# A change to a kernel

A Trainium2 kernel in Tile for eight cores. Each change is traced through the code before it is run; then its result is given, and at the end why.

## The reference

~~~python
import math
import jax, jax.numpy as jnp
from jax import lax
import numpy as np
D_MODEL = 2048
BATCH = 1
SEQ = 1024
DEPTH = 1
CHUNK = 64
HEAD_DIM = 64
N_HEADS = 16
N_KV_HEADS = 2
GROUP = N_HEADS // N_KV_HEADS
ATTN_WIDTH = N_HEADS * HEAD_DIM
KV_WIDTH = N_KV_HEADS * HEAD_DIM
WINDOW = 128
WINDOW_CHUNKS = WINDOW // CHUNK
BAND = WINDOW_CHUNKS * CHUNK
N_BUCKETS = 32
MAX_DISTANCE = 128
CONV_WIDTH = D_MODEL // 2
CONV_K = 3
D_MIX = ATTN_WIDTH + CONV_WIDTH
SPLIT_SIZES = (ATTN_WIDTH, KV_WIDTH, KV_WIDTH, ATTN_WIDTH,
               CONV_WIDTH, CONV_WIDTH, CONV_WIDTH, CONV_WIDTH)
SPLIT_POINTS = tuple(int(s) for s in np.cumsum(SPLIT_SIZES)[:-1])
IN_COLS = int(sum(SPLIT_SIZES))
EPS = 1e-6
NEG = -1e30
kernel_name = "hymba_swa_sink_shortconv_t5bias"
def rmsnorm(x, w):
    xf = x.astype(jnp.float32)
    y = xf * lax.rsqrt(jnp.mean(xf * xf, axis=-1, keepdims=True) + EPS)
    return (y * w.astype(jnp.float32)).astype(x.dtype)
def t5_bucket(rel):
    n = -rel
    half = N_BUCKETS // 2
    ret = (n < 0).astype(np.int32) * half
    n = np.abs(n)
    max_exact = half // 2
    nf = np.maximum(n, 1).astype(np.float32)
    large = max_exact + (np.log(nf / max_exact) / math.log(MAX_DISTANCE / max_exact)
                         * (half - max_exact)).astype(np.int32)
    large = np.minimum(large, half - 1)
    return ret + np.where(n < max_exact, n, large).astype(np.int32)
def band_bias(rel_bias):
    i = np.arange(CHUNK)[:, None]
    j = np.arange(BAND)[None, :]
    rel = j - (WINDOW_CHUNKS - 1) * CHUNK - i
    bucket = jnp.asarray(t5_bucket(rel))
    b = jnp.take(rel_bias.astype(jnp.float32), bucket, axis=0)
    return jnp.transpose(b, (2, 0, 1)).reshape(N_KV_HEADS, GROUP, CHUNK, BAND)
def make_band(t):
    parts = []
    for s in reversed(range(WINDOW_CHUNKS)):
        if s == 0:
            parts.append(t)
        else:
            pad = [(0, 0)] * t.ndim
            pad[1] = (s, 0)
            parts.append(jnp.pad(t, pad)[:, :-s])
    return jnp.concatenate(parts, axis=2)
def swa_sink_attention(q, k, v, sinks, rel_bias):
    b_, s_, _ = q.shape
    nc = s_ // CHUNK
    q = q.reshape(b_, nc, CHUNK, N_KV_HEADS, GROUP, HEAD_DIM)
    kb = make_band(k.reshape(b_, nc, CHUNK, N_KV_HEADS, HEAD_DIM))
    vb = make_band(v.reshape(b_, nc, CHUNK, N_KV_HEADS, HEAD_DIM))
    logits = jnp.einsum('bnqkgd,bnskd->bnkgqs', q, kb).astype(jnp.float32)
    logits = logits * (1.0 / math.sqrt(HEAD_DIM)) + band_bias(rel_bias)[None, None]
    key_back = (WINDOW_CHUNKS - 1) - jnp.arange(BAND) // CHUNK
    valid = jnp.arange(nc)[:, None] >= key_back[None, :]
    logits = jnp.where(valid[None, :, None, None, None, :], logits, NEG)
    sink = sinks.astype(jnp.float32).reshape(1, 1, N_KV_HEADS, GROUP, 1, 1)
    m = jnp.maximum(jnp.max(logits, axis=-1, keepdims=True), sink)
    p = jnp.exp(logits - m)
    denom = jnp.sum(p, axis=-1, keepdims=True) + jnp.exp(sink - m)
    p = (p / denom).astype(vb.dtype)
    o = jnp.einsum('bnkgqs,bnskd->bnqkgd', p, vb)
    return o.reshape(b_, s_, ATTN_WIDTH)
def short_gated_conv(h, c_gate, b_gate, conv_w, conv_b):
    u = c_gate * h
    up = jnp.pad(u, ((0, 0), (CONV_K - 1, 0), (0, 0)))
    s_ = u.shape[1]
    y = conv_b
    for t in range(CONV_K):
        y = y + conv_w[t] * up[:, t:t + s_]
    return b_gate * y
def setup_float32(seed: int = 0) -> dict:
    key = jax.random.key(0)
    ks = jax.random.split(key, 9)
    f32 = jnp.float32
    x = jax.random.normal(ks[0], (BATCH, SEQ, D_MODEL), f32)
    norm_w = 1.0 + 0.02 * jax.random.normal(ks[1], (DEPTH, D_MODEL), f32)
    w_in = jax.random.normal(ks[2], (DEPTH, D_MODEL, IN_COLS), f32) * D_MODEL ** -0.5
    sinks = jax.random.normal(ks[3], (DEPTH, N_HEADS), f32)
    conv_w = jax.random.normal(ks[4], (DEPTH, CONV_K, CONV_WIDTH), f32) * CONV_K ** -0.5
    conv_b = 0.01 * jax.random.normal(ks[5], (DEPTH, CONV_WIDTH), f32)
    w_out = jax.random.normal(ks[6], (DEPTH, D_MIX, D_MODEL), f32) * D_MIX ** -0.5
    rel_bias = 0.5 * jax.random.normal(ks[7], (N_BUCKETS, N_HEADS), f32)
    final_norm_w = 1.0 + 0.02 * jax.random.normal(ks[8], (D_MODEL,), f32)
    return {"x": x, "norm_w": norm_w, "w_in": w_in, "sinks": sinks,
            "conv_w": conv_w, "conv_b": conv_b, "w_out": w_out,
            "rel_bias": rel_bias, "final_norm_w": final_norm_w}
def reference_float32(x, norm_w, w_in, sinks, conv_w, conv_b, w_out, rel_bias, final_norm_w):
    for l in range(DEPTH):
        hn = rmsnorm(x, norm_w[l])
        proj = jnp.einsum('bsd,de->bse', hn, w_in[l])
        q, k, v, g_attn, h, c_gate, b_gate, g_conv = jnp.split(proj, SPLIT_POINTS, axis=-1)
        attn = swa_sink_attention(q, k, v, sinks[l], rel_bias)
        conv = short_gated_conv(h, c_gate, b_gate, conv_w[l], conv_b[l])
        mixed = jnp.concatenate([attn * jax.nn.silu(g_attn),
                                 conv * jax.nn.silu(g_conv)], axis=-1)
        x = x + jnp.einsum('bse,ed->bsd', mixed, w_out[l])
    return rmsnorm(x, final_norm_w)
_drawn_inputs = setup_float32
def setup_float32(seed=0):
    import zlib
    import numpy as np
    out = dict(_drawn_inputs(seed))
    spreads = {}
    factors = {'norm_w': 3.449, 'sinks': 64.0, 'conv_b': 61.587, 'final_norm_w': 8.186, 'rel_bias': 5.706}
    for name, (base, spread) in spreads.items():
        noise = np.random.default_rng([zlib.crc32(name.encode()), seed]).standard_normal(out[name].shape)
        drawn = base * np.exp(spread * noise) if base else spread * noise
        out[name] = __import__('jax').numpy.asarray(drawn.astype(out[name].dtype))
    for name, factor in factors.items():
        out[name] = (out[name] * factor).astype(out[name].dtype)
    return out
def setup_inputs():
    return {k: jnp.asarray(v).astype(jnp.bfloat16) for k, v in setup_float32(0).items()}
def reference(**inputs):
    out = reference_float32(**{k: v.astype(jnp.float32) for k, v in inputs.items()})
    return jax.tree.map(lambda v: v.astype(jnp.bfloat16), out)
~~~

## The kernel

This version passes the check below. Lines that stand in the diff are not repeated here, as marked.

~~~python
import math
import numpy as np
import concourse.bass as bass
# ... lines 4 to 9 stand in the diff
ACTF = mybir.ActivationFunctionType
AX = mybir.AxisListType
D = 2048
KT = 16
HALO = 64
TOK = 512
EPS = 1e-6
NEG8 = -8e30
def input_shard_spec():
    q = ("core_b", "hbm")
    return {
        "w_out": (None, None, q),
        "sinks": (None, q),
        "conv_w": (None, None, q),
        "conv_b": (None, q),
        "rel_bias": (None, q),
        "final_norm_w": (q,),
    }
def _onehot():
    rel = np.arange(192) - 127
    n = -rel
    half, me = 16, 8
    ret = (n < 0).astype(np.int32) * half
    n = np.abs(n)
    nf = np.maximum(n, 1).astype(np.float32)
    large = me + (np.log(nf / me) / math.log(128 / me) * (half - me)).astype(np.int32)
    large = np.minimum(large, half - 1)
    b = ret + np.where(n < me, n, large).astype(np.int32)
# ... lines 38 to 103 stand in the diff
        nc.sync.dma_start(
# ... lines 105 to 236 stand in the diff
            nc.vector.tensor_reduce(mx[:], S[:], axis=AX.X, op=ALU.max)
            mm = wk.tile([128, 2, 2], F32, name="mm")
            nc.vector.scalar_tensor_tensor(
                mm[:], mx[:], 0.125, sinkf[:].unsqueeze(1).to_broadcast([128, 2, 2]), op0=ALU.mult, op1=ALU.max
            )
            nm = wk.tile([128, 2, 2], F32, name="nm")
            nc.vector.tensor_scalar(nm[:], mm[:], -1.0, None, op0=ALU.mult)
# ... lines 244 to 352 stand in the diff
~~~

## The check

Each version is built for the chip and then run in the instruction-level simulator with its race detector on. The run must end, and the outputs must be finite and agree with the reference within bounds. A version can fail by a data race, a semaphore race, a deadlock, NaN or inf, wrong values, a read of memory that it has not written, or a refusal by the build. The simulator fills memory that was never written with NaN and refuses most reads of bytes that still belong to an earlier tile. Tile gives a tile its slot at its first write; tiles of one tag take their slots in the order in which the code first writes them, while other ready work may be reordered; a deadlock over slots is found when the kernel is built.

## Change 1, to the kernel above

~~~diff
--- before.py
+++ after.py
@@ -4,6 +4,8 @@
 import concourse.tile as tile
 from concourse import mybir
 from concourse.masks import make_identity
+from concourse.libnrt import PhysicalAddress, get_dma_mask_from_physical, logical_to_physical_core_id
+from concourse.kernels.custom_comms.operand import DstId, remote_transfer
 BF = mybir.dt.bfloat16
 F32 = mybir.dt.float32
 ALU = mybir.AluOpType
@@ -38,66 +40,171 @@
     e = np.zeros((32, 192), np.float32)
     e[b, np.arange(192)] = 8.0
     return e
+HALF_GROUP = 4
+ENGINES = 16
+def _routes(parity):
+    phys = [logical_to_physical_core_id(lg, parity, trn_type="TRN2") for lg in range(128)]
+    table = {}
+    for lg, ps in enumerate(phys):
+        chip = lg - lg % 8
+        rank = lg % 8
+        first = chip + rank - rank % 4
+        taken, group = 0, []
+        for r in range(first, first + 4):
+            pd = phys[r]
+            free = get_dma_mask_from_physical(ps, pd) & ~taken
+            eng = [e for e in range(ENGINES) if free >> e & 1][:4]
+            assert len(eng) == 4
+            m = sum(1 << e for e in eng)
+            taken |= m
+            group.append((pd, m))
+        root = phys[chip]
+        table[ps] = (rank, group, (root, get_dma_mask_from_physical(ps, root)))
+    return table
 def kernel(tc, ins, outs):
     nc = tc.nc
     x, w_in = ins["x"], ins["w_in"]
     out = outs[0]
-    pid_sp = nc.sync.partition_id()
-    half_sp, cq_sp = pid_sp // 4, pid_sp % 4
-    pid_act = nc.scalar.partition_id()
-    cq_act = pid_act % 4
-    pid_v = nc.vector.partition_id()
-    half_v, cq_v = pid_v // 4, pid_v % 4
+    ET = mybir.EngineType
+    routes = [_routes(0), _routes(1)]
     with (
         tc.sbuf_pool(name="sb", bufs=1) as sb,
         tc.sbuf_pool(name="wk", bufs=2) as wk,
-        tc.sbuf_pool(name="wts", bufs=7) as wts,
         tc.psum_pool(name="ps", bufs=1) as ps,
         tc.tile_pool(name="dr", bufs=1, space=bass.MemoryType.DRAM) as dr,
+        tc.manual_schedule(engines={ET.PE, ET.SP}),
     ):
-        xT = sb.tile([128, KT, HALO + TOK], BF, name="xT")
-        seg = {"q": 0, "kv": 1024, "g": 1280, "h": 2304, "c": 3328, "b": 4352, "gc": 5376}
-        W = {}
-        for n in seg:
-            W[n] = wts.tile([128, KT, 256], BF, tag="w", name="w_" + n)
-        wv = w_in[0].rearrange("(k p) c -> p k c", p=128)
-        def load_w(n, k0, k1):
-            if n == "kv":
-                src = wv[:, k0:k1, 1024:1280]
-            else:
-                src = wv[:, k0:k1, bass.ds(cq_act * 256 + seg[n], 256)]
-            nc.scalar.dma_start(out=W[n][:, k0:k1, :], in_=src)
-        def load_x(k0, k1):
-            nc.sync.dma_start_transpose(
-                out=xT[:, k0:k1, HALO:],
-                in_=x[0][bass.ds(half_sp * 512, 512), 128 * k0 : 128 * k1],
-            )
+        warm = sb.tile([128, 512], BF, name="warm")
+        nc.vector.memset(warm[:], 0.0)
+        wps = ps.tile([128, 512], F32, tag="b7", name="wps")
+        for _ in range(9):
+            nc.tensor.matmul(wps[:], warm[:, 0:128], warm[:], start=True, stop=True)
         params = sb.tile([24, 128], BF, name="params")
         nc.scalar.dma_start(out=params[0:16, :], in_=ins["norm_w"][0].rearrange("(a b) -> a b", a=16))
         nc.scalar.dma_start(out=params[16:22, :], in_=ins["conv_w"][0].rearrange("t (a b) -> (t a) b", a=2))
         nc.scalar.dma_start(out=params[22:24, :], in_=ins["conv_b"][0].rearrange("(a b) -> a b", a=2))
+        pid_sp = nc.sync.partition_id()
+        half_sp, cq_sp = pid_sp // 4, pid_sp % 4
+        pid_v = nc.vector.partition_id()
+        half_v, cq_v = pid_v // 4, pid_v % 4
+        xT = sb.tile([128, KT, HALO + TOK], BF, name="xT")
+        Wkv = sb.tile([128, KT, 256], BF, tag="wA", name="Wkv")
+        Wq = sb.tile([128, KT, 256], BF, tag="wB", name="Wq")
+        Wg = sb.tile([128, KT, 2, 256], BF, tag="wC", name="Wg")
+        Wc = sb.tile([128, KT, 3, 256], BF, name="Wc")
+        wv = w_in[0].rearrange("(k p) c -> p k c", p=128)
+        w5 = w_in[0][:, 1280:6400].rearrange("(k p) (s c) -> p k s c", p=128, s=5)
+        csl = bass.ds(cq_sp * 256, 256)
         ks = [(0, 1), (1, 2), (2, 4), (4, 8), (8, 12), (12, 16)]
-        for k0, k1 in ks:
-            load_x(k0, k1)
-            for n in ("kv", "q", "g", "gc"):
-                load_w(n, k0, k1)
-        nc.sync.dma_start_transpose(
-            out=xT[:, :, 0:HALO], in_=x[0][bass.ds(half_sp * 448, 64), :]
-        )
-        for n in ("h", "c", "b"):
-            for k0, k1 in ((0, 8), (8, 16)):
-                load_w(n, k0, k1)
+        def load_x(k0, k1):
+            nc.sync.dma_start_transpose(
+                out=xT[:, k0:k1, HALO:], in_=x[0][bass.ds(half_sp * 512, 512), 128 * k0 : 128 * k1]
+            )
+        def load_kv(eng, k0, k1):
+            eng.dma_start(out=Wkv[:, k0:k1, :], in_=wv[:, k0:k1, 1024:1280])
+        load_kv(nc.scalar, 0, 2)
         relb = sb.tile([32, 4], BF, name="relb")
-        nc.sync.dma_start(out=relb[:], in_=ins["rel_bias"][:, :])
+        nc.gpsimd.dma_start(out=relb[:], in_=ins["rel_bias"][:, :])
         eh = nc.inline_tensor(_onehot(), name="t5_onehot")
         eh_sb = sb.tile([32, 192], F32, name="eh_sb")
-        nc.sync.dma_start(out=eh_sb[:], in_=eh[:, :])
+        nc.gpsimd.dma_start(out=eh_sb[:], in_=eh[:, :])
         sink = sb.tile([128, 2], BF, name="sink")
         for h in range(2):
             src = ins["sinks"][0].rearrange("(p h) -> h p", h=2)[h : h + 1, :]
-            nc.sync.dma_start(out=sink[64 * h : 64 * h + 64, :], in_=src.to_broadcast([64, 2]))
-        fw = sb.tile([128, 512], BF, name="fw")
-        nc.sync.dma_start(out=fw[:], in_=ins["final_norm_w"].rearrange("(a b) -> a b", a=1).to_broadcast([128, 512]))
+            nc.gpsimd.dma_start(out=sink[64 * h : 64 * h + 64, :], in_=src.to_broadcast([64, 2]))
+        identf = sb.tile([128, 128], F32, name="identf")
+        make_identity(nc, identf[:])
+        ident = sb.tile([128, 128], BF, name="ident")
+        nc.vector.tensor_copy(ident[:], identf[:])
+        ones = sb.tile([128, 2], F32, name="ones")
+        nc.vector.memset(ones[:], 1.0)
+        mhalf = sb.tile([128, 8], F32, name="mhalf")
+        nc.vector.memset(mhalf[:], -0.5)
+        epsb = sb.tile([128, 1], F32, name="epsb")
+        nc.vector.memset(epsb[:], EPS)
+        flags = sb.tile([128, 4], F32, name="flags")
+        nc.vector.memset(flags[:, 0:1], 0.0)
+        nc.vector.memset(flags[:, 1:2], 1.0)
+        nc.vector.memset(flags[:, 2:3], NEG8)
+        nc.vector.memset(flags[:, 3:4], 0.0)
+        keep = sb.tile([128, 1], F32, name="keep")
+        negm = sb.tile([128, 1], F32, name="negm")
+        pT_ps = ps.tile([128, 24], BF, tag="b7", name="pT_ps")
+        nc.tensor.transpose(pT_ps[:], params[:], ident[0:24, 0:24])
+        pT = sb.tile([128, 24], F32, name="pT")
+        nc.vector.tensor_copy(pT[:], pT_ps[:])
+        for gi, (k0, k1) in enumerate(ks):
+            load_x(k0, k1)
+            if k0 >= 2:
+                load_kv(nc.sync, k0, k1)
+            nc.sync.dma_start(out=Wq[:, k0:k1, :], in_=wv[:, k0:k1, csl])
+            if k1 - k0 == 1:
+                nc.sync.dma_start(out=Wg[:, k0, :, :], in_=w5[:, k0, 0:5:4, csl])
+            else:
+                for s in range(2):
+                    nc.sync.dma_start(out=Wg[:, k0:k1, s, :], in_=w5[:, k0:k1, 4 * s, csl])
+            if gi == 3:
+                nc.sync.dma_start_transpose(out=xT[:, :, 0:HALO], in_=x[0][bass.ds(half_sp * 448, 64), :])
+        relf = sb.tile([32, 4], F32, name="relf")
+        nc.vector.tensor_copy(relf[:], relb[:])
+        nc.vector.tensor_copy(keep[:], flags[:, bass.ds(half_v, 1)])
+        nc.vector.tensor_copy(negm[:], flags[:, bass.ds(half_v + 2, 1)])
+        t_sb = sb.tile([4, 192], BF, name="t_sb")
+        xs0 = sb.tile([128, 2, HALO + TOK], BF, name="xs0")
+        xs = [xs0[:, k] if k < 2 else xT[:, k] for k in range(KT)]
+        acc = sb.tile([128, HALO + TOK], F32, name="acc")
+        wkv = sb.tile([128, KT, 2, 64], BF, name="wkv")
+        P1 = [ps.tile([128, TOK], F32, tag=f"b{i}", name=f"p1_{i}") for i in range(7)]
+        def lhs1(i, k):
+            if i == 0:
+                return wkv[:, k, :, :].rearrange("p a b -> p (a b)")
+            j = (i - 1) % 2
+            if i < 3:
+                return Wq[:, k, 128 * j : 128 * j + 128]
+            return Wg[:, k, (i - 3) // 2, 128 * j : 128 * j + 128]
+        def mm1(i, k):
+            nc.tensor.matmul(P1[i][:], lhs1(i, k), xs[k][:, HALO:], start=(k == 0), stop=(k == KT - 1))
+        for k0, k1 in [(0, 2)] + ks[2:]:
+            nc.vector.tensor_copy(
+                wkv[:, k0:k1, :, :],
+                Wkv[:, k0:k1, :].rearrange("p k (s h c) -> p k s h c", s=2, h=2)[:, :, :, bass.ds(cq_v // 2, 1), :].rearrange("p k s o c -> p k s (o c)"),
+            )
+            for k in range(k0, k1):
+                sq = wk.tile([128, TOK], F32, tag="w0", name="sq")
+                nc.scalar.activation(sq[:], xT[:, k, HALO:], ACTF.Square)
+                nc.vector.tensor_scalar(xs[k][:, HALO:], xT[:, k, HALO:], pT[:, k : k + 1], None, op0=ALU.mult)
+                if k == 0:
+                    nc.vector.tensor_copy(acc[:, HALO:], sq[:])
+                else:
+                    nc.vector.tensor_add(acc[:, HALO:], acc[:, HALO:], sq[:])
+                if k < 12:
+                    for i in range(7):
+                        mm1(i, k)
+                if k == 3:
+                    t_ps = ps.tile([4, 192], F32, tag="b7", name="t_ps")
+                    nc.tensor.matmul(t_ps[:], relf[:], eh_sb[:], start=True, stop=True)
+                    nc.vector.tensor_copy(t_sb[:], t_ps[:])
+            if k0 == 8:
+                sqh = sb.tile([128, KT, HALO], F32, name="sqh")
+                nc.scalar.activation(sqh[:], xT[:, :, 0:HALO], ACTF.Square)
+                nc.vector.tensor_tensor(
+                    xs0[:, :, 0:HALO], xT[:, 0:2, 0:HALO], pT[:, 0:2].unsqueeze(2).to_broadcast([128, 2, HALO]), op=ALU.mult
+                )
+                nc.vector.tensor_tensor(
+                    xT[:, 2:, 0:HALO], xT[:, 2:, 0:HALO], pT[:, 2:KT].unsqueeze(2).to_broadcast([128, KT - 2, HALO]), op=ALU.mult
+                )
+                nc.vector.tensor_reduce(acc[:, 0:HALO], sqh[:].rearrange("p k t -> p t k"), axis=AX.X, op=ALU.add)
+        scr = dr.tile([4, 64, 192], BF, name="scr")
+        nc.sync.dma_start(out=scr[:], in_=t_sb[:].unsqueeze(1).to_broadcast([4, 64, 192]))
+        for k0, k1 in ((0, 8), (8, 16)):
+            for s in range(3):
+                nc.sync.dma_start(out=Wc[:, k0:k1, s, :], in_=w5[:, k0:k1, 1 + s, csl])
+        bias = sb.tile([128, 2, 2, 128], BF, name="bias")
+        sf = scr[:].rearrange("h i u -> h (i u)")
+        for p in range(2):
+            for h in range(2):
+                src = sf[2 * p + h : 2 * p + h + 1, 63 : 63 + 64 * 191].rearrange("o (i u) -> (o i) u", u=191)[:, 0:128]
+                nc.sync.dma_start(out=bias[64 * h : 64 * h + 64, 0, p, :], in_=src)
         wo = sb.tile([128, KT, 512], BF, name="wo")
         nc.sync.dma_start(out=wo[:], in_=ins["w_out"][0].rearrange("(k p) c -> p k c", p=128))
         xres = sb.tile([128, 4, 512], BF, name="xres")
@@ -105,132 +212,79 @@
             out=xres[:],
             in_=x[0][bass.ds(half_sp * 512, 512), bass.ds(cq_sp * 512, 512)].rearrange("(t p) c -> p t c", p=128),
         )
-        ident = sb.tile([128, 128], BF, name="ident")
-        make_identity(nc, ident[:])
-        ones = sb.tile([128, 128], F32, name="ones")
-        nc.vector.memset(ones[:], 1.0)
-        flags = sb.tile([128, 4], F32, name="flags")
-        nc.vector.memset(flags[:, 0:1], 0.0)
-        nc.vector.memset(flags[:, 1:2], 1.0)
-        nc.vector.memset(flags[:, 2:3], NEG8)
-        nc.vector.memset(flags[:, 3:4], 0.0)
-        keep = sb.tile([128, 1], F32, name="keep")
-        nc.vector.tensor_copy(keep[:], flags[:, bass.ds(half_v, 1)])
-        negm = sb.tile([128, 1], F32, name="negm")
-        nc.vector.tensor_copy(negm[:], flags[:, bass.ds(half_v + 2, 1)])
-        mhalf = sb.tile([128, 8], F32, name="mhalf")
-        nc.vector.memset(mhalf[:], -0.5)
-        epsb = sb.tile([128, 1], F32, name="epsb")
-        nc.vector.memset(epsb[:], EPS)
-        pT_ps = ps.tile([128, 24], BF, tag="b7", name="pT_ps")
-        nc.tensor.transpose(pT_ps[:], params[:], ident[0:24, 0:24])
-        pT = sb.tile([128, 24], F32, name="pT")
-        nc.vector.tensor_copy(pT[:], pT_ps[:])
-        relf = sb.tile([32, 4], F32, name="relf")
-        nc.vector.tensor_copy(relf[:], relb[:])
-        t_ps = ps.tile([4, 192], F32, tag="b7", name="t_ps")
-        nc.tensor.matmul(t_ps[:], relf[:], eh_sb[:], start=True, stop=True)
-        t_sb = sb.tile([4, 192], BF, name="t_sb")
-        nc.vector.tensor_copy(t_sb[:], t_ps[:])
-        scr = dr.tile([4, 64, 192], BF, name="scr")
-        nc.sync.dma_start(out=scr[:], in_=t_sb[:].unsqueeze(1).to_broadcast([4, 64, 192]))
-        bias = sb.tile([128, 2, 2, 128], BF, name="bias")
-        sf = scr[:].rearrange("h i u -> h (i u)")
-        for p in range(2):
-            for h in range(2):
-                src = sf[2 * p + h : 2 * p + h + 1, 63 : 63 + 64 * 191].rearrange("o (i u) -> (o i) u", u=191)[:, 0:128]
-                nc.sync.dma_start(out=bias[64 * h : 64 * h + 64, 0, p, :], in_=src)
+        fw = sb.tile([128, 512], BF, name="fw")
+        nc.sync.dma_start(out=fw[:], in_=ins["final_norm_w"].rearrange("(a b) -> a b", a=1).to_broadcast([128, 512]))
         nc.vector.tensor_copy(bias[:, 1, :, :], bias[:, 0, :, :])
         bias0 = sb.tile([128, 2, 2, 128], BF, name="bias0")
         nc.vector.tensor_copy(bias0[:], bias[:])
-        nc.vector.tensor_scalar(
-            bias0[:, 0, :, 0:64], bias[:, 0, :, 0:64], negm[:], None, op0=ALU.add
-        )
-        xs = xT
-        acc = sb.tile([128, HALO + TOK], F32, name="acc")
-        wkv = sb.tile([128, KT, 2, 64], BF, name="wkv")
-        blocks1 = [("kv", 0), ("q", 0), ("q", 1), ("g", 0), ("g", 1), ("gc", 0), ("gc", 1)]
-        P1 = [ps.tile([128, TOK], F32, tag=f"b{i}", name=f"p1_{i}") for i in range(7)]
-        for k0, k1 in ks:
-            nc.vector.tensor_copy(
-                wkv[:, k0:k1, :, :],
-                W["kv"][:, k0:k1, :].rearrange("p k (s h c) -> p k s h c", s=2, h=2)[:, :, :, bass.ds(cq_v // 2, 1), :].rearrange("p k s o c -> p k s (o c)"),
-            )
+        nc.vector.tensor_scalar(bias0[:, 0, :, 0:64], bias[:, 0, :, 0:64], negm[:], None, op0=ALU.add)
+        sinkf = sb.tile([128, 2], F32, name="sinkf")
+        nc.vector.tensor_copy(sinkf[:], sink[:])
+        st = ps.tile([128, 8], F32, tag="b7", name="st")
+        blk = [HALO, HALO + 128, HALO + 256, HALO + 384, 0]
+        for j, b in enumerate(blk):
+            nc.tensor.matmul(st[:, j : j + 1], acc[:, b : b + 128], ones[:, 0:1], start=True, stop=True, skip_group_check=True)
+        r = sb.tile([128, 5], F32, name="r")
+        nc.vector.tensor_scalar(r[:], st[:, 0:5], 1.0 / D, EPS, op0=ALU.mult, op1=ALU.add)
+        nc.gpsimd.tensor_tensor(r[:], r[:], mhalf[:, 0:5], op=ALU.pow)
+        for i in (0, 1):
+            for k in range(12, KT):
+                mm1(i, k)
+        RB = sb.tile([128, HALO + TOK], F32, name="RB")
+        RBp = ps.tile([128, TOK], F32, tag="b7", name="RBp")
+        for j in range(4):
+            nc.tensor.matmul(RBp[:, 128 * j : 128 * j + 128], r[:, j : j + 1].to_broadcast([128, 128]), identf[:], start=True, stop=True, skip_group_check=True)
+        nc.scalar.copy(RB[:, HALO:], RBp[:])
+        for k in range(12, KT):
+            mm1(2, k)
+        hb = ps.tile([128, 2, HALO], F32, tag="b7", name="hb")
+        nc.tensor.matmul(hb[:, 0, :], r[:, 4:5].to_broadcast([128, 128]), identf[:, 0:HALO], start=True, stop=True, skip_group_check=True)
         for k in range(KT):
-            sq = wk.tile([128, TOK], F32, name="sq")
-            nc.scalar.activation(sq[:], xT[:, k, HALO:], ACTF.Square)
-            nc.vector.tensor_scalar(
-                xs[:, k, HALO:], xT[:, k, HALO:], pT[:, k : k + 1], None, op0=ALU.mult
-            )
-            if k == 0:
-                nc.vector.tensor_copy(acc[:, HALO:], sq[:])
-            else:
-                nc.vector.tensor_add(acc[:, HALO:], acc[:, HALO:], sq[:])
-            for i, (n, j) in enumerate(blocks1):
-                lhs = wkv[:, k, :, :].rearrange("p a b -> p (a b)") if n == "kv" else W[n][:, k, 128 * j : 128 * j + 128]
-                nc.tensor.matmul(P1[i][:], lhs, xs[:, k, HALO:], start=(k == 0), stop=(k == KT - 1))
-        sqh = sb.tile([128, KT, HALO], F32, name="sqh")
-        nc.scalar.activation(sqh[:], xT[:, :, 0:HALO], ACTF.Square)
-        nc.vector.tensor_tensor(
-            xs[:, :, 0:HALO], xT[:, :, 0:HALO], pT[:, 0:KT].unsqueeze(2).to_broadcast([128, KT, HALO]), op=ALU.mult
-        )
-        nc.vector.tensor_reduce(acc[:, 0:HALO], sqh[:].rearrange("p k t -> p t k"), axis=AX.X, op=ALU.add)
-        RB = sb.tile([128, HALO + TOK], F32, name="RB")
-        for a, b in ((HALO, HALO + TOK), (0, HALO)):
-            st = ps.tile([128, b - a], F32, tag="b7", name="st")
-            nc.tensor.matmul(st[:], ones[:], acc[:, a:b], start=True, stop=True)
-            nc.scalar.activation(RB[:, a:b], st[:], ACTF.Sqrt, scale=1.0 / D, bias=epsb[:])
-        nc.vector.reciprocal(RB[:], RB[:])
-        RB2 = sb.tile([128, HALO + TOK], F32, name="RB2")
-        nc.vector.tensor_mul(RB2[:], RB[:], RB[:])
-        kvh = ps.tile([128, HALO], F32, tag="b7", name="kvh")
-        for k in range(KT):
-            nc.tensor.matmul(kvh[:], wkv[:, k, :, :].rearrange("p a b -> p (a b)"), xs[:, k, 0:HALO], start=(k == 0), stop=(k == KT - 1))
+            nc.tensor.matmul(hb[:, 1, :], lhs1(0, k), xs[k][:, 0:HALO], start=(k == 0), stop=(k == KT - 1), skip_group_check=True)
+        nc.scalar.copy(RB[:, 0:HALO], hb[:, 0, :])
+        for i in (3, 4, 5, 6):
+            for k in range(12, KT):
+                mm1(i, k)
         kvT = sb.tile([128, HALO + TOK], BF, name="kvT")
+        kT2 = sb.tile([128, HALO + TOK], BF, name="kT2")
         nc.vector.tensor_mul(kvT[:, HALO:], P1[0][:], RB[:, HALO:])
-        nc.vector.tensor_mul(kvT[:, 0:HALO], kvh[:], RB[:, 0:HALO])
-        kT2 = sb.tile([128, HALO + TOK], BF, name="kT2")
-        nc.scalar.copy(kT2[0:64, :], kvT[0:64, :])
-        nc.scalar.copy(kT2[64:128, :], kvT[0:64, :])
-        qT, sg, sgc = [], [], []
+        qT = []
         for p in range(2):
             t = sb.tile([128, TOK], BF, name=f"qT{p}")
             nc.vector.tensor_mul(t[:], P1[1 + p][:], RB[:, HALO:])
             qT.append(t)
-        def silu_half2(dst, src_ps):
-            gs = wk.tile([128, TOK], F32, name="gs")
-            nc.vector.tensor_mul(gs[:], src_ps[:], RB[:, HALO:])
-            th = wk.tile([128, TOK], F32, name="th")
+        nc.vector.tensor_mul(kvT[:, 0:HALO], hb[:, 1, :], RB[:, 0:HALO])
+        nc.scalar.copy(kT2[64:128, :], kvT[0:64, :])
+        sg = []
+        gst = []
+        for i in range(4):
+            gs = wk.tile([128, TOK], F32, tag=f"gs{i % 2}", name="gs")
+            nc.vector.tensor_mul(gs[:], P1[3 + i][:], RB[:, HALO:])
+            th = sb.tile([128, TOK], F32, name=f"th{i}")
             nc.scalar.activation(th[:], gs[:], ACTF.Tanh, scale=0.5)
-            nc.vector.scalar_tensor_tensor(dst[:], th[:], 1.0, gs[:], op0=ALU.add, op1=ALU.mult)
-        for p in range(2):
-            t = sb.tile([128, TOK], F32, name=f"sg{p}")
-            silu_half2(t, P1[3 + p])
+            t = sb.tile([128, TOK], BF, name=f"sg{i}")
             sg.append(t)
-        for p in range(2):
-            t = sb.tile([128, TOK], F32, name=f"sgc{p}")
-            silu_half2(t, P1[5 + p])
-            sgc.append(t)
-        mine = sb.tile([128, 2, 4, 256], BF, name="mine")
+            gst.append((gs, th))
+        RB2 = sb.tile([128, HALO + TOK], F32, name="RB2")
         vt_ps = ps.tile([128, 8, 128], BF, tag="b0", name="vt_ps")
         for n in range(8):
             nc.tensor.transpose(vt_ps[:, n, :], kvT[:, 64 * n : 64 * n + 128], ident[:])
         v_sb = sb.tile([128, 8, 64], BF, name="v_sb")
-        nc.vector.tensor_copy(v_sb[:], vt_ps[:, :, 64:128])
-        sinkf = sb.tile([128, 2], F32, name="sinkf")
-        nc.vector.tensor_copy(sinkf[:], sink[:])
+        nc.scalar.copy(v_sb[:], vt_ps[:, :, 64:128])
         PT = sb.tile([128, 16, 128], BF, name="PT")
-        for s in range(4):
-            S = ps.tile([128, 2, 2, 128], F32, tag="b1", name="S")
+        Pns = {}
+        def scores(s, bank):
+            S = ps.tile([128, 2, 2, 128], F32, tag=bank, name="S")
             bt = bias0 if s == 0 else bias
             nc.tensor.matmul(S[:], ident[:], bt[:], start=True, stop=False, skip_group_check=True)
             for c in range(2):
                 n = 2 * s + c
                 for p in range(2):
                     for h in range(2):
-                        r = slice(64 * h, 64 * h + 64)
+                        r_ = slice(64 * h, 64 * h + 64)
+                        kt = kvT if h == 0 else kT2
                         nc.tensor.matmul(
-                            S[r, c, p, :], qT[p][r, 64 * n : 64 * n + 64], kT2[r, 64 * n : 64 * n + 128],
+                            S[r_, c, p, :], qT[p][r_, 64 * n : 64 * n + 64], kt[r_, 64 * n : 64 * n + 128],
                             start=False, stop=True, skip_group_check=True,
                         )
             mx = wk.tile([128, 2, 2], F32, name="mx")
@@ -244,109 +298,181 @@
             sd = wk.tile([128, 2, 2], F32, name="sd")
             nc.vector.tensor_tensor(sd[:], sinkf[:].unsqueeze(1).to_broadcast([128, 2, 2]), mm[:], op=ALU.subtract)
             es = wk.tile([128, 2, 2], F32, name="es")
-            nc.scalar.activation(es[:], sd[:], ACTF.Exp)
             den = wk.tile([128, 2, 2], F32, name="den")
-            E = wk.tile([128, 2, 2, 128], F32, name="E")
+            E = wk.tile([128, 2, 2, 128], F32, tag="w0", name="E")
             for c in range(2):
                 for p in range(2):
                     nc.scalar.activation(
                         E[:, c, p, :], S[:, c, p, :], ACTF.Exp, scale=0.125,
                         bias=nm[:, c, p : p + 1], accum_out=den[:, c, p : p + 1],
                     )
+            nc.scalar.activation(es[:], sd[:], ACTF.Exp)
             nc.vector.tensor_add(den[:], den[:], es[:])
             nc.vector.reciprocal(den[:], den[:])
             Pn = wk.tile([128, 2, 2, 128], BF, name="Pn")
-            nc.vector.tensor_tensor(
-                Pn[:], E[:], den[:].unsqueeze(3).to_broadcast([128, 2, 2, 128]), op=ALU.mult
-            )
-            pt_ps = ps.tile([128, 4, 128], BF, tag="b2", name="pt_ps")
+            nc.vector.tensor_tensor(Pn[:], E[:], den[:].unsqueeze(3).to_broadcast([128, 2, 2, 128]), op=ALU.mult)
+            Pns[s] = Pn
+        def transp(s, bank):
+            pt_ps = ps.tile([128, 4, 128], BF, tag=bank, name="pt_ps")
             for i in range(4):
-                nc.tensor.transpose(pt_ps[:, i, :], Pn[:, i // 2, i % 2, :], ident[:])
+                nc.tensor.transpose(pt_ps[:, i, :], Pns[s][:, i // 2, i % 2, :], ident[:])
             nc.scalar.copy(PT[:, 4 * s : 4 * s + 4, :], pt_ps[:])
-        for p in range(2):
-            O = ps.tile([128, TOK], F32, tag=f"b{3+p}", name=f"O{p}")
+        m_at = sb.tile([128, 2, TOK], BF, name="m_at")
+        m_cA = sb.tile([128, 2, 256], BF, name="m_cA")
+        m_cB = [sb.tile([128, 256], BF, name=f"m_cB{j}") for j in range(2)]
+        def gate(i):
+            gs, th = gst[i]
+            nc.vector.scalar_tensor_tensor(sg[i][:], th[:], 1.0, gs[:], op0=ALU.add, op1=ALU.mult)
+        def values(p, bank):
+            O = ps.tile([128, TOK], F32, tag=bank, name=f"O{p}")
             for n in range(8):
                 for h in range(2):
                     nc.tensor.matmul(
                         O[64 * h : 64 * h + 64, 64 * n : 64 * n + 64], v_sb[:, n, :], PT[:, 2 * n + p, 64 * h : 64 * h + 64],
                         start=True, stop=True, skip_group_check=True,
                     )
-            nc.vector.scalar_tensor_tensor(
-                mine[:, :, p, :], O[:].rearrange("q (t c) -> q t c", t=2), 0.5, sg[p][:].rearrange("q (t c) -> q t c", t=2),
-                op0=ALU.mult, op1=ALU.mult,
-            )
+            nc.vector.scalar_tensor_tensor(m_at[:, p, :], O[:], 0.5, sg[p][:], op0=ALU.mult, op1=ALU.mult)
         u = [sb.tile([128, 2 + TOK], F32, name=f"u{j}") for j in range(2)]
-        for part in range(2):
+        def conv(part, j, banks, dst):
             t0 = HALO + 256 * part
             lo = t0 - 2 if part == 0 else t0
             nt = 258 if part == 0 else 256
-            for j in range(2):
-                hp = ps.tile([128, 258], F32, tag=f"b{5}", name="hp")
-                cp = ps.tile([128, 258], F32, tag=f"b{6}", name="cp")
-                bp = ps.tile([128, 256], F32, tag=f"b{7}", name="bp")
+            hp = ps.tile([128, 258], F32, tag=banks[0], name="hp")
+            cp = ps.tile([128, 258], F32, tag=banks[1], name="cp")
+            bp = ps.tile([128, 256], F32, tag=banks[2], name="bp")
+            for i, (t, a, n) in enumerate(((hp, lo, nt), (cp, lo, nt), (bp, t0, 256))):
                 for k in range(KT):
-                    nc.tensor.matmul(hp[:, 0:nt], W["h"][:, k, 128 * j : 128 * j + 128], xs[:, k, lo : lo + nt], start=(k == 0), stop=(k == KT - 1))
-                for k in range(KT):
-                    nc.tensor.matmul(cp[:, 0:nt], W["c"][:, k, 128 * j : 128 * j + 128], xs[:, k, lo : lo + nt], start=(k == 0), stop=(k == KT - 1))
-                for k in range(KT):
-                    nc.tensor.matmul(bp[:], W["b"][:, k, 128 * j : 128 * j + 128], xs[:, k, t0 : t0 + 256], start=(k == 0), stop=(k == KT - 1))
-                o = lo - HALO + 2
-                hs = wk.tile([128, 258], F32, name="hs")
-                nc.vector.tensor_mul(hs[:, 0:nt], hp[:, 0:nt], RB2[:, lo : lo + nt])
-                nc.vector.tensor_mul(u[j][:, o : o + nt], hs[:, 0:nt], cp[:, 0:nt])
-                if part == 0:
-                    nc.vector.tensor_scalar(u[j][:, 0:2], u[j][:, 0:2], keep[:], None, op0=ALU.mult)
-                b0 = 256 * part
-                cw = lambda t: pT[:, 16 + 2 * t + j : 17 + 2 * t + j]
-                y = wk.tile([128, 256], F32, name="y")
-                nc.scalar.activation(y[:], u[j][:, b0 : b0 + 256], ACTF.Identity, scale=cw(0), bias=pT[:, 22 + j : 23 + j])
-                nc.vector.scalar_tensor_tensor(y[:], u[j][:, b0 + 1 : b0 + 257], cw(1), y[:], op0=ALU.mult, op1=ALU.add)
-                nc.vector.scalar_tensor_tensor(y[:], u[j][:, b0 + 2 : b0 + 258], cw(2), y[:], op0=ALU.mult, op1=ALU.add)
-                bs = wk.tile([128, 256], F32, name="bs")
-                nc.vector.tensor_mul(bs[:], bp[:], RB[:, t0 : t0 + 256])
-                z = wk.tile([128, 256], F32, name="z")
-                nc.gpsimd.tensor_tensor(z[:], y[:], sgc[j][:, b0 : b0 + 256], op=ALU.mult)
-                nc.vector.scalar_tensor_tensor(mine[:, part, 2 + j, :], bs[:], 0.5, z[:], op0=ALU.mult, op1=ALU.mult)
-        rg = [list(range(8))]
-        rec = [wts.tile([128, 8, 2, 256], BF, tag="w", name=f"rec{t}") for t in range(4)]
-        with tc.collective(replica_groups=rg, shared_outs=[r[:] for r in rec], sems=4) as cc:
-            for n, (t, kind) in enumerate(((0, 0), (1, 0), (0, 1), (1, 1))):
-                i = cc.remote_dma_broadcast_einops(rec[2 * t + kind][:], mine[:, t, 2 * kind : 2 * kind + 2], remote_sem=cc.sems[n], repeat="R p f c -> S p R f c")
-                cc.wait_inc(cc.sems[n], i, acquire=[rec[2 * t + kind][:]])
+                    nc.tensor.matmul(t[:, 0:n], Wc[:, k, i, 128 * j : 128 * j + 128], xs[k][:, a : a + n], start=(k == 0), stop=(k == KT - 1))
+            o = lo - HALO + 2
+            hs = wk.tile([128, 258], F32, name="hs")
+            nc.vector.tensor_mul(hs[:, 0:nt], hp[:, 0:nt], RB2[:, lo : lo + nt])
+            nc.vector.tensor_mul(u[j][:, o : o + nt], hs[:, 0:nt], cp[:, 0:nt])
+            if part == 0:
+                nc.vector.tensor_scalar(u[j][:, 0:2], u[j][:, 0:2], keep[:], None, op0=ALU.mult)
+            b0 = 256 * part
+            cw = lambda t: pT[:, 16 + 2 * t + j : 17 + 2 * t + j]
+            y = wk.tile([128, 256], F32, name="y")
+            nc.scalar.activation(y[:], u[j][:, b0 : b0 + 256], ACTF.Identity, scale=cw(0), bias=pT[:, 22 + j : 23 + j])
+            nc.vector.scalar_tensor_tensor(y[:], u[j][:, b0 + 1 : b0 + 257], cw(1), y[:], op0=ALU.mult, op1=ALU.add)
+            nc.vector.scalar_tensor_tensor(y[:], u[j][:, b0 + 2 : b0 + 258], cw(2), y[:], op0=ALU.mult, op1=ALU.add)
+            z = wk.tile([128, 256], F32, name="z")
+            nc.vector.tensor_mul(z[:], RB[:, t0 : t0 + 256], sg[2 + j][:, b0 : b0 + 256])
+            nc.vector.scalar_tensor_tensor(z[:], y[:], 0.5, z[:], op0=ALU.mult, op1=ALU.mult)
+            nc.vector.tensor_mul(dst, bp[:], z[:])
+        scores(0, "b1")
+        scores(1, "b7")
+        gate(0)
+        gate(1)
+        nc.vector.tensor_mul(RB2[:], RB[:], RB[:])
+        gate(2)
+        conv(0, 0, ("b2", "b3", "b4"), m_cA[:, 0, :])
+        transp(0, "b0")
+        transp(1, "b1")
+        scores(2, "b7")
+        scores(3, "b0")
+        gate(3)
+        conv(0, 1, ("b5", "b6", "b1"), m_cA[:, 1, :])
+        transp(2, "b7")
+        transp(3, "b0")
+        values(0, "b1")
+        values(1, "b7")
+        r_at = sb.tile([128, 4, 2, TOK], BF, name="r_at")
+        r_cA = sb.tile([128, 4, 2, 256], BF, name="r_cA")
+        r_cB = [sb.tile([128, 4, 256], BF, name=f"r_cB{j}") for j in range(2)]
+        yr = [
+            sb.tile([128, 8, 516], BF, tag="wA", name="yr0"),
+            sb.tile([128, 8, 516], BF, tag="wB", name="yr1"),
+        ]
+        yr23 = sb.tile([128, 2, 8, 516], BF, tag="wC", name="yr23")
+        nc.gpsimd.memset(yr[0][:], 0.0)
+        nc.gpsimd.memset(yr[1][:], 0.0)
+        nc.gpsimd.memset(yr23[:], 0.0)
+        yv = [yr[0][:], yr[1][:], yr23[:, 0], yr23[:, 1]]
         ysend = sb.tile([128, 4, 516], BF, name="ysend")
-        for t in range(2):
-            mixc = []
-            for kind in range(2):
-                m = wk.tile([128, 4, 2, 256], BF, name="mixc")
-                nc.vector.tensor_copy(m[:].rearrange("p a b c -> p (a b c)"), rec[2 * t + kind][:].rearrange("p (h a) b c -> p h (a b c)", h=2)[:, bass.ds(half_v, 1), :].rearrange("p o f -> p (o f)"))
-                mixc.append(m)
-            for tb in range(2):
-                T = 2 * t + tb
-                op = ps.tile([128, 512], F32, tag=f"b{T}", name=f"op{T}")
+        with tc.collective(
+            replica_groups=[list(range(8))],
+            shared_outs=[r_at[:], r_cA[:], r_cB[0][:], r_cB[1][:], yr[0][:], yr[1][:], yr23[:]],
+            sems=9,
+        ) as cc:
+            def group_send(pieces):
+                for arm in tc.SwitchCoreId([ET.Pool], n=256):
+                    rank, group, _ = routes[arm.node_id_4 & 1][arm.pa.phys]
+                    for s, src, dst in pieces:
+                        transfers = []
+                        for pd, m in group:
+                            pa = PhysicalAddress.from_phys(pd)
+                            transfers.append(remote_transfer(
+                                dst_ids=[DstId(rid=pa.rid, pnc=pa.pnc)], dma_engine_mask=m,
+                                remote_sem=cc.sems[s].sem, src=src, dst=dst[:, rank % 4],
+                            ))
+                        cc.remote_dma_fused(transfers)
+                for s, src, dst in pieces:
+                    cc.wait_inc(cc.sems[s], ENGINES, acquire=[dst])
+            def root_send(pieces):
+                for arm in tc.SwitchCoreId([ET.Pool], n=256):
+                    table = routes[arm.node_id_4 & 1]
+                    rank, _, (pd, m) = table[arm.pa.phys]
+                    pa = PhysicalAddress.from_phys(pd)
+                    for s, src, dst in pieces:
+                        cc.remote_dma_fused([remote_transfer(
+                            dst_ids=[DstId(rid=pa.rid, pnc=pa.pnc)], dma_engine_mask=m,
+                            remote_sem=cc.sems[s].sem, src=src, dst=dst[:, rank],
+                        )])
+                        if rank == 0:
+                            got = sum(bin(v[2][1]).count("1") for v in table.values() if v[2][0] == pd)
+                            cc.wait_inc(cc.sems[s], got, acquire=[dst])
+            conv(1, 0, ("b2", "b3", "b4"), m_cB[0][:])
+            conv(1, 1, ("b5", "b6", "b0"), m_cB[1][:])
+            group_send([(0, m_at[:], r_at[:]), (1, m_cA[:], r_cA[:]), (2, m_cB[0][:], r_cB[0][:]), (3, m_cB[1][:], r_cB[1][:])])
+            def lhs2(kk, T):
+                t0 = 128 * T
+                if kk < 8:
+                    return r_at[:, kk // 2, kk % 2, t0 : t0 + 128]
+                a, j = (kk - 8) % 4, (kk - 8) // 4
+                if T < 2:
+                    return r_cA[:, a, j, t0 : t0 + 128]
+                return r_cB[j][:, a, t0 - 256 : t0 - 128]
+            def wrow(kk):
+                if kk < 8:
+                    return kk
+                return 8 + 2 * ((kk - 8) % 4) + (kk - 8) // 4
+            def proj(T, c0, c1, bank):
+                n = c1 - c0
+                op = ps.tile([128, 512], F32, tag=bank, name=f"op{T}")
                 for kk in range(KT):
-                    kind, a, f = kk // 8, kk % 8 // 2, kk % 2
-                    nc.tensor.matmul(op[:], mixc[kind][:, a, f, 128 * tb : 128 * tb + 128], wo[:, kk, :], start=(kk == 0), stop=(kk == KT - 1))
-                yf = wk.tile([128, 512], F32, name="yf")
-                nc.vector.tensor_add(yf[:], op[:], xres[:, T, :])
-                junk = wk.tile([128, 512], F32, name="junk")
+                    nc.tensor.matmul(op[:, 0:n], lhs2(kk, T), wo[:, wrow(kk), c0:c1], start=(kk == 0), stop=(kk == KT - 1))
+                yf = wk.tile([128, 512], F32, tag="gs0", name="yf")
+                nc.vector.tensor_add(yf[:, 0:n], op[:, 0:n], xres[:, T, c0:c1])
+                junk = wk.tile([128, 512], F32, tag="w2", name="junk")
                 ss = wk.tile([128, 1], F32, name="ss")
-                nc.scalar.activation(junk[:], yf[:], ACTF.Square, accum_out=ss[:])
-                nc.gpsimd.tensor_tensor(ysend[:, T, 0:512], yf[:], fw[:], op=ALU.mult)
+                nc.scalar.activation(junk[:, 0:n], yf[:, 0:n], ACTF.Square, accum_out=ss[:])
+                nc.vector.tensor_mul(ysend[:, T, c0:c1], yf[:, 0:n], fw[:, c0:c1])
+                return ss
+            def sums(T, ss):
                 nc.vector.tensor_copy(ysend[:, T, 512:513], ss[:])
                 nc.vector.tensor_tensor(ysend[:, T, 513:514], ss[:], ysend[:, T, 512:513], op=ALU.subtract)
-                nc.vector.memset(ysend[:, T, 514:516], 0.0)
-        yr = [wts.tile([128, 8, 516], BF, tag="w", name=f"yr{T}") for T in range(4)]
-        with tc.collective(replica_groups=rg, shared_outs=[r[:] for r in yr], sems=4) as cc:
-            for T in range(4):
-                i = cc.remote_dma_broadcast_einops(yr[T][:], ysend[:, T], remote_sem=cc.sems[T], repeat="R p c -> S p R c")
-                cc.wait_inc(cc.sems[T], i, acquire=[yr[T][:]])
-        for T in range(4):
-            sst = wk.tile([128, 2], F32, name="sst")
-            nc.vector.tensor_reduce(sst[:], yr[T][:, :, 512:514].rearrange("p (h a) o -> p h a o", h=2), axis=AX.XY, op=ALU.add)
-            nc.vector.tensor_scalar(sst[:], sst[:], 1.0 / D, EPS, op0=ALU.mult, op1=ALU.add)
-            rs = wk.tile([128, 2], F32, name="rs")
-            nc.gpsimd.tensor_tensor(rs[:], sst[:], mhalf[:, 0:2], op=ALU.pow)
-            for h in range(2):
-                o = wk.tile([128, 4, 512], BF, name="o")
-                nc.vector.tensor_scalar(o[:], yr[T][:, 4 * h : 4 * h + 4, 0:512], rs[:, h : h + 1], None, op0=ALU.mult)
-                nc.sync.dma_start(out=out[0][512 * h + 128 * T : 512 * h + 128 * T + 128, :].rearrange("p (a c) -> p a c", a=4), in_=o[:])
+            def final(T):
+                sst = wk.tile([128, 2], F32, name="sst")
+                nc.vector.tensor_reduce(sst[:], yv[T][:, :, 512:514].rearrange("p (h a) o -> p h a o", h=2), axis=AX.XY, op=ALU.add)
+                rs = wk.tile([128, 2], F32, name="rs")
+                nc.scalar.activation(rs[:], sst[:], ACTF.Sqrt, scale=1.0 / D, bias=epsb[:])
+                nc.vector.reciprocal(rs[:], rs[:])
+                for h in range(2):
+                    o = wk.tile([128, 4, 512], BF, name="o")
+                    nc.vector.tensor_scalar(o[:], yv[T][:, 4 * h : 4 * h + 4, 0:512], rs[:, h : h + 1], None, op0=ALU.mult)
+                    nc.sync.dma_start(out=out[0][512 * h + 128 * T : 512 * h + 128 * T + 128, :].rearrange("p (a c) -> p a c", a=4), in_=o[:])
+            nc.gpsimd.memset(ysend[:, :, 512:516], 0.0)
+            sums(0, proj(0, 0, 512, "b1"))
+            sums(1, proj(1, 0, 512, "b7"))
+            root_send([(4, ysend[:, 0], yv[0]), (5, ysend[:, 1], yv[1])])
+            sums(2, proj(2, 0, 512, "b2"))
+            final(0)
+            root_send([(6, ysend[:, 2], yv[2])])
+            sa = proj(3, 0, 256, "b3")
+            final(1)
+            sb_ = proj(3, 256, 512, "b4")
+            nc.vector.tensor_add(sb_[:], sa[:], sb_[:])
+            sums(3, sb_)
+            root_send([(7, ysend[:, 3, 0:256], yv[3][:, :, 0:256]), (8, ysend[:, 3, 256:516], yv[3][:, :, 256:516])])
+            final(2)
+            final(3)
~~~

### Trace

1. The hunks, in the diff's order.
- Imports and `_routes`: per physical core, its rank, four group destinations with engine masks, and one root with a mask.
- Loads: `W` becomes `Wkv`/`Wq`/`Wg`/`Wc` on tags wA, wB, wC and an untagged tile. PE and SP are in manual order.
- Warm-up: nine matmuls into b7. The x scale goes to `xs0` for k<2 and in place in `xT` otherwise.
- Norm statistics: `st`, `r`, `RBp`, `hb`, all on b7.
- Attention and conv: new banks, bf16 `sg`, split `m_at`, `m_cA`, `m_cB`.
- Exchange: one collective, nine semaphores, `group_send` and `root_send`. `yr` tiles take tags wA, wB, wC.
- Projection and final norm: `proj`, `sums`, `final`.

2. Weight indices. `w5` starts at column 1280 with five pieces of 1024: s=0 g, 1 h, 2 c, 3 b, 4 gc. The old `seg` gives 1280, 2304, 3328, 4352, 5376, which is the same. `Wg` takes s=0 and `4 * s`=4; `Wc` takes 1, 2, 3, and conv reads i=0,1,2 as h, c, b. `load_kv(nc.scalar, 0, 2)` covers k 0 and 1, and `if k0 >= 2` covers the rest. All 16 k are written before `wkv` reads them.

3. Does scaling in place destroy a value still needed? At k=0 and 1 the product goes to `xs0`. At k=2 `sq` reads `xT[:, 2, HALO:]` before the write, and Tile orders that pair. At k=15 it is the same. For the halo, `sqh` reads all of `xT[:, :, 0:HALO]` first, then `xs0` and `xT[:, 2:]` are written. The halo transpose is issued at gi=3, ahead of any reader.

4. Statistics. `st[:, j]` is acc[128 features, 128 tokens] transposed times ones, giving one token per partition. Column 4 starts at 0, so its partitions 0..63 are the halo. `r` becomes (mean+EPS)^-0.5 on GpSimd, with both operands in SBUF. `RBp` multiplies a broadcast column by `identf`, so out[m,n]=r[n]. For the halo, `identf[:, 0:HALO]` picks tokens 0..63. Both operands are fp32.

5. Could the start flags in b7 erase a partial sum? The Trainium skill's PSUM page says a first matmul clears the written-bits of the whole bank on the quadrants it writes, not its data. `hb[:, 0]` is complete before `hb[:, 1]` opens at k=0, and no further start comes before k=15. The open P1 groups are in b0 to b6. `t_ps` at k=3 is in b7. No accumulation loses its bits.

6. Bank order, since PE is in program order. b7: wps, pT_ps, t_ps, st, RBp, hb, S1, S2, pt2, O1, op1. b0: P1[0], vt, pt0, S3, pt3, bp of conv(1,1). b1: P1[1], S0, pt1, bp of conv(0,1), O0, op0. For S2 on b7, S1's readers are the max and exp of `scores(1)`, which need no later matmul. For bp of conv(0,1) on b1, `transp(1)` comes earlier and its copy is on ScalarE. For P1[2..4] under conv(0,0), qT1, gs0 and gs1 read them without any later PE instruction. No circle forms.

7. Two-slot tags. `Pn`: slots 0 and 1 are taken by scores 0 and 1, freed by transp 0 and 1, then reused by scores 2 and 3. gs0 holds i=0 and 2, gs1 holds i=1 and 3; `yf` on gs0 comes after the gates. `ss`: T=2, then the two halves of T=3, where the third reuses the slot freed by `sums(2)`. All of these release.

8. Attention operands. `kT2` rows 0:64 are no longer written; `kt = kvT if h == 0 else kT2` reads only rows 64:128 of `kT2`. Conv: z = RB·sg, then y·0.5·z, then times `bp`; the old formula regrouped. Part 1 reads u columns 256..513; part 0 wrote 0..257 and part 1 writes 258..513.

9. Space. Tags wA+wB+wC take 33,024 bytes, `xT` 18,432, `Wc` 24,576, `wo` 16,384, the r tiles 16,384, and the other sb tiles about 62,000, giving roughly 171,000. wk is about 16,400 per slot set, twice, 32,800. The total of about 204,000 is against about 208 KiB usable, more than 8 KB free, more than the 5 KiB band.

10. group_send counts. Each core sends to four cores, four distinct engines each, into slot rank%4. A receiver gets 4 sources × 4 engines = 16 = `ENGINES`, and semaphores 0..3 each serve one piece. Slots 0..3 of r_at, r_cA and r_cB[j] are all filled. `wrow(8)`=8 and `wrow(12)`=9 match slot a=0 with j=0 and j=1; `wrow(15)`=15. The assertion on four free engines depends on the mask helper, whose lines are left out.

11. root_send. Eight ranks write `dst[:, rank]`, and rank 0 waits for the sum of mask bits over entries whose root is `pd`: its own chip's eight, across all their masks. Semaphores 4 to 8 are each waited for once. Columns 0:256 and 256:516 of yv[3] use separate semaphores 7 and 8. Can a peer's write meet the root's memset of `yr`? The memset precedes the collective, which lists yr[0], yr[1] and yr23 in `shared_outs`; the collective's ready signals, which peers wait for, separate them.

12. Ranks 1 to 7 receive nothing into `yr`. `final` there reads zeros that the memset wrote: the sum is 0, rs = 1/sqrt(1e-6) = 1000, o = 0. This is finite and is not an unwritten read, but those cores store zeros to their `out`. Only rank 0 of the chip holds the result. Which core's `out` is compared is not printed. The memsets and the consistent root table show an output meant to be taken from the root.

13. final on the root. Slots 4h..4h+3 are half h; columns 512 and 513 hold the high and low parts of the sum. The GpSimd memset of `ysend[:, :, 512:516]` precedes `sums` in code, and Tile keeps that overlapping order. `sb_` receives `sa` before `sums(3)`. The result agrees with the reference.

14. Forecast. No data race, slot circle or count mismatch follows from the lines. The riskiest new access is the remote write into `yr` over zeroed weight slots, closed by the collective over `shared_outs` and rank 0's `wait_inc` of the exact bit count. The remaining doubt is wrong values, should zero outputs from the other ranks be compared. A pass is the likelier result.

Verdict before the run: it passes the check (chance of passing: 69 in 100).

### Result

The version passed the check.

## Why change 1 passed

A near version gave wrong values:

~~~text
AssertionError: relative error 1.042460e+00 > 2e-2
assert 1.0424600517596212 < 0.02
~~~

From that version to this one:

~~~diff
--- before.py
+++ after.py
@@ -171,7 +171,7 @@
             )
             for k in range(k0, k1):
-                nc.vector.tensor_scalar(xs[k][:, HALO:], xT[:, k, HALO:], pT[:, k : k + 1], None, op0=ALU.mult)
                 sq = wk.tile([128, TOK], F32, tag="w0", name="sq")
                 nc.scalar.activation(sq[:], xT[:, k, HALO:], ACTF.Square)
+                nc.vector.tensor_scalar(xs[k][:, HALO:], xT[:, k, HALO:], pT[:, k : k + 1], None, op0=ALU.mult)
                 if k == 0:
                     nc.vector.tensor_copy(acc[:, HALO:], sq[:])
@@ -261,5 +261,5 @@
             gs = wk.tile([128, TOK], F32, tag=f"gs{i % 2}", name="gs")
             nc.vector.tensor_mul(gs[:], P1[3 + i][:], RB[:, HALO:])
-            th = wk.tile([128, TOK], F32, tag="w2", name="th")
+            th = sb.tile([128, TOK], F32, name=f"th{i}")
             nc.scalar.activation(th[:], gs[:], ACTF.Tanh, scale=0.5)
             t = sb.tile([128, TOK], BF, name=f"sg{i}")
~~~

The easiest place to break is the in-place scale. `xs` is `xs0[:, k] if k < 2 else xT[:, k]`, so for k = 2 to 15 the `tensor_scalar` writes over the very `xT[:, k, HALO:]` that `Square` needs. In the passing version `nc.scalar.activation(sq[:], xT[:, k, HALO:], ACTF.Square)` is written first, so Tile keeps the scale behind that read, and `acc` sums squares of raw x, as `rmsnorm` asks.

The near version has the scale first. Its read is then equally well ordered, after the write: no race, only another value. For 14 of 16 k, `sq` holds (x·norm_w)². With `norm_w` near 3.449 the squares grow about 11.9 times, the mean about 10.5 times, and `r` shrinks by about 3.2. The halo keeps its right factor, since `sqh` reads `xT[:, :, 0:HALO]` before its scaling. So q, k, v and the gates of the own tokens are too small, finite and wrong: relative error 1.04 against 2e-2.

The rule is from the code and Tile's ordering: program order decides which value an overlapping read sees. The second hunk moves `th` from two rotating `w2` slots to four tiles; Tile orders slot reuse, so it changes storage and waiting, not values. Neither hunk was run alone.

On a chip. No chip run of this version is shown, and a pass in the simulator leaves that open.

The trace in hindsight. Step 3 decided it: "At k=2 `sq` reads `xT[:, 2, HALO:]` before the write" is exactly what the near version loses. One statement is false: step 1 puts `r` on b7 with `st`, `RBp` and `hb`, but `r = sb.tile([128, 5], F32, name="r")` lies in SBUF; step 4 treats it so, and no conclusion rests on the slip. The space sum, the group count of 16, the bank lists and the columns of `u` agree with the code on recount. Step 10 rested on the mask helper, whose lines are left out; the build passed, so its assertion of four free engines held. Step 12 left open which core's `out` is compared; the pass shows that the zeros of ranks 1 to 7 do no harm to the check. Step 14 named the remote write into `yr` as the riskiest access, while the run given shows the in-place scale.

To carry over. When a change makes an elementwise result overwrite its own input, list every other reader of the raw input and check that each is written before the overwrite; Tile orders the pair either way and reports nothing if the order is the wrong one.
